# A change to a kernel

A Trainium2 kernel in Tile for eight cores. Each change is traced through the code before it is run; then its result is given, and at the end why.

## The inputs

From the reference program:

~~~python
D_MODEL = 1024
BATCH = 1
SEQ = 2048
DEPTH = 2
HEAD_DIM = 64
GRID_W = 64
NQ_A = 4
NKV_A = 2
NQ_B = 4
NKV_B = 2
NH_C = 4
NQ_D = 4
NKV_D = 2
DIFF_DIM = HEAD_DIM // 2
BRANCH_W = 4 * HEAD_DIM
D_MIX = 4 * BRANCH_W
D_IN = (2 * NQ_A + 2 * NKV_A) * HEAD_DIM + (2 * NQ_B + 2 * NKV_B) * HEAD_DIM + 4 * NH_C * HEAD_DIM + (2 * NQ_D + 2 * NKV_D) * 2 * DIFF_DIM
Q_BLOCK = 128
WINDOW = 128
NA_KH = 8
NA_KW = 16
ROPE_THETA = 10000.0
EPS = 1e-6
NEG_INF = -1e30
kernel_name = "hybrid_parallel_heads_encoder"
_drawn_inputs = setup_float32
def setup_float32(seed: int = 0) -> dict:
    key = jax.random.key(0)
    ks = jax.random.split(key, 14)
    f32 = jnp.float32
    nrm = lambda k, shp: jax.random.normal(k, shp, dtype=f32)
    return {
        "x": nrm(ks[0], (BATCH, SEQ, D_MODEL)),
        "norm_g": 1.0 + 0.02 * nrm(ks[1], (DEPTH, D_MODEL)),
        "w_in": nrm(ks[2], (DEPTH, D_MODEL, D_IN)) * D_MODEL ** -0.5,
        "w_out": nrm(ks[3], (DEPTH, D_MIX, D_MODEL)) * D_MIX ** -0.5,
        "qn_a": 1.0 + 0.02 * nrm(ks[4], (DEPTH, HEAD_DIM)),
        "kn_a": 1.0 + 0.02 * nrm(ks[5], (DEPTH, HEAD_DIM)),
        "sink_b": 0.5 * nrm(ks[6], (DEPTH, NQ_B)),
        "rpb_c": 0.1 * nrm(ks[7], (DEPTH, NH_C, 2 * NA_KH - 1, 2 * NA_KW - 1)),
        "lam_q1": 0.1 * nrm(ks[8], (DEPTH, DIFF_DIM)),
        "lam_k1": 0.1 * nrm(ks[9], (DEPTH, DIFF_DIM)),
        "lam_q2": 0.1 * nrm(ks[10], (DEPTH, DIFF_DIM)),
        "lam_k2": 0.1 * nrm(ks[11], (DEPTH, DIFF_DIM)),
        "subln_d": 1.0 + 0.02 * nrm(ks[12], (DEPTH, 2 * DIFF_DIM)),
        "final_g": 1.0 + 0.02 * nrm(ks[13], (D_MODEL,)),
    }
def setup_float32(seed=0):
    import zlib
    import numpy as np
    out = dict(_drawn_inputs(seed))
    spreads = {}
    factors = {'norm_g': 4.137,
     'qn_a': 8.0,
     'kn_a': 8.0,
     'sink_b': 8.0,
     'rpb_c': 8.0,
     'lam_k1': 4.473,
     'subln_d': 8.0,
     'final_g': 2.742}
    for name, (base, spread) in spreads.items():
        noise = np.random.default_rng([zlib.crc32(name.encode()), seed]).standard_normal(out[name].shape)
        drawn = base * np.exp(spread * noise) if base else spread * noise
        out[name] = __import__('jax').numpy.asarray(drawn.astype(out[name].dtype))
    for name, factor in factors.items():
        out[name] = (out[name] * factor).astype(out[name].dtype)
    return out
def setup_inputs():
    return {k: jnp.asarray(v).astype(jnp.bfloat16) for k, v in setup_float32(0).items()}
~~~

## The kernel

This version passes the check below. Parts that the changes do not touch are left out, as marked.

~~~python
import math
import numpy as np
import concourse.bass as bass
from concourse import mybir
AF = mybir.ActivationFunctionType
OP = mybir.AluOpType
AX = mybir.AxisListType
BF, F16, F32 = mybir.dt.bfloat16, mybir.dt.float16, mybir.dt.float32
S, D, HD = 2048, 1024, 64
EPS = 1e-6
RG = [list(range(8))]
MASKED = -1.0e30
# ... lines 13 to 50 left out
def kernel(tc, ins, outs):
    import ml_dtypes
    nc = tc.nc
    V, A, G, T = nc.vector, nc.scalar, nc.gpsimd, nc.tensor
# ... lines 55 to 60 left out
    gp = nc.dram_tensor("rpb_lin", [8, GLEN], BF)
    evb = nc.dram_tensor("evb", [8, 128, 2 * 768], F16)
    ET = mybir.EngineType
    LSTART = (10, 4)
    QROW = (0, 32, 96, 64)
    def bc(ap, shape):
        return ap.to_broadcast(shape)
    with (
        tc.sbuf_pool(name="const", bufs=1) as cst,
        tc.sbuf_pool(name="work", bufs=2) as wk,
        tc.psum_pool(name="ps", bufs=1) as ps,
        tc.manual_schedule(engines={ET.SP}),
    ):
        NB = {"T": 2, "S": 2, "acc": 1, "M": 1}
        def bank(tag, shape, dtype=F32, name=None):
            return ps.tile(shape, dtype, name=name or tag, tag=tag, bufs=NB[tag])
        rr = [0]
        cycle = ["TSTM"]
        def anybank(shape, dtype, name):
# ... lines 80 to 89 stand in the diff
            return g_
        ng = load_gain(ins["norm_g"][0])
        wtiles = {}
        loaded = []
        wall = [None, 0]
        def load_w(l, names):
            if "ka" in names:
                wall[:] = [cst.tile([128, 8 * 3328], BF, name="wall", tag="W"), 0]
            for g in names:
# ... lines 99 to 101 left out
                loaded.append(nc.sync.dma_start(out=w, in_=ins["w_in"][l][:, o:o + n].rearrange("(k p) c -> p k c", p=128)))
                wtiles[g] = w
        def load_wo(l):
            w = cst.tile([128, 8, D], BF, name="wo", tag="wo")
            nc.sync.dma_start(out=w[:], in_=ins["w_out"][l].rearrange("(k p) c -> p k c", p=128))
# ... lines 107 to 109 left out
        rope = cst.tile([128, 2, 320], F32, name="rope")
        nc.sync.dma_start(out=rope[:], in_=rope_d[bass.ds(pid * 256, 256), :].rearrange("(t p) c -> p t c", p=128))
        def bload(name, n):
            t_ = cst.tile([128, n], BF, name=name + "_b")
            src = ins[name]
            src = src[:] if len(src.shape) == 1 else src.rearrange("l n -> (l n)")
# ... lines 116 to 120 left out
        def late_loads(after):
            w0 = len(loaded)
            load_w(0, names[6:])
            for d in loaded[w0:]:
                tc.add_manual_dep(d.ins, after.ins.name, mybir.DependencyInfo(mybir.DependencyClass.Sync, mybir.DependencyReason.DATA), reason="exchange first")
            m = cst.tile([128, 2, 1152], BF, name="mask")
            nc.sync.dma_start(out=m[:], in_=mask_d[bass.ds(pid, 1)].rearrange("o p t c -> p (o t) c"))
            return m
        ident = cst.tile([128, 128], F16, name="ident")
        G.memset(ident[:], 0.0)
        G.affine_select(out=ident[:], in_=ident[:], pattern=[[-1, 128]], compare_op=OP.not_equal, fill=1.0, base=0, channel_multiplier=1)
        flip = cst.tile([128, 128], BF, name="flip")
        G.memset(flip[:], 0.0)
        G.affine_select(out=flip[:], in_=flip[:], pattern=[[1, 128]], compare_op=OP.not_equal, fill=8.0, base=-127, channel_multiplier=1)
        one1 = cst.tile([128, 1], F16, name="one1")
        G.memset(one1[:], 1.0)
        mhalf = cst.tile([128, 8], F32, name="mhalf")
        G.memset(mhalf[:], -0.5)
        def rsqrt(out, ss, n, width):
# ... lines 140 to 149 stand in the diff
            V.memset(ktok[t][:], 0.0)
            for o in (64, 128 + 32, 256, 256 + 96):
                V.memset(ktok[t][:, o:o + 1], 1.0)
            QA[t] = cst.tile([128, 4, 128], F16, name=f"QA{t}")
# ... lines 154 to 161 stand in the diff
            for i, (gain, sc) in enumerate(((qn, 0.125), (kn, 1.0))):
                g_ = gain[:, l * 64:(l + 1) * 64]
                V.scalar_tensor_tensor(tab[:, :, 2 * i, :], rope[:, :, 0:64], sc, bc(g_.unsqueeze(1), [128, 2, 64]), op0=OP.mult, op1=OP.mult)
                gv = g_.rearrange("p (u two h) -> p u two h", two=2, h=16)
                for t in range(2):
# ... lines 167 to 172 left out
        dq = cst.tile([128, 2, 64], F32, name="dq")
        nlam = cst.tile([128, 2], F32, name="nlam")
        gsub = {}
        sink = cst.tile([128, 8], F32, name="sink")
        def small_consts(lq1, lk1, lq2, lk2, subln, sinkb):
            lt = wk.tile([128, 2, 64], F32, name="lt", tag="rt1")
            le = cst.tile([128, 2, 2], F32, name="le")
            V.tensor_mul(lt[:, 0, :], lq1[:], lk1[:])
            V.tensor_mul(lt[:, 1, :], lq2[:], lk2[:])
            V.reduce_sum(le[:], lt[:].rearrange("p i (l d) -> p i l d", l=2), axis=AX.X)
# ... lines 183 to 199 left out
        def bias_rows(l):
            r = cst.tile([128, 4, 896], BF, name="biasr", tag="biasr")
            for hd in range(4):
                nc.sync.dma_start(out=r[:, hd, :], in_=bass.AP(gp, (l * 4 + hd) * GLEN + GOFF - 384 - 127, [[1, 128], [1, 896]]))
            biasr[0] = r
        hT = {}
        gate = {}
        qs1, qs2 = {}, {}
        mix = {}
        last = {}
        def norm_rstd(x):
            junk = wk.tile([128, D], BF, name="junk", tag="mT", bufs=1)
            ss = wk.tile([128, 2], F32, name="ss", tag="ss")
            for i in range(2):
                c = slice(i * 512, i * 512 + 512)
                A.activation(junk[:, c], x[:, c], AF.Square, accum_out=ss[:, i:i + 1])
            r = wk.tile([128, 1], F32, name="rstd", tag="rstd")
            t_ = wk.tile([128, 1], F32, name="rsq", tag="rsq", bufs=4)
            G.tensor_tensor(t_[:], ss[:, 0:1], ss[:, 1:2], op=OP.add)
            last["pow"] = rsqrt(r[:], t_[:], D, 1)
            return r
# ... lines 221 to 227 stand in the diff
                last["h"] = V.scalar_tensor_tensor(h[:, c], x[:, c], r[:], ng[:, c], op0=OP.mult, op1=OP.mult)
                pt = anybank([128, 4, 128], F16, "hTp")
                for k in range(4):
                    T.transpose(pt[:, k, :], h[:, (4 * i + k) * 128:(4 * i + k + 1) * 128], ident[:])
                A.activation(o[:, 4 * i:4 * i + 4, :], pt[:], AF.Copy)
            hT[t] = o
            yield
        def proj(t, g):
            n = GROUPS[g][1]
            p = anybank([128, n], F32, "z_" + g)
            for k in range(8):
                last["z"] = T.matmul(p[:], lhsT=hT[t][:, k, :], rhs=wtiles[g][:, k, :], start=(k == 0), stop=(k == 7))
            return p
        def rot(z, ctab, stab, units, half):
            w = units * 2 * half
            m = ctab.shape[1] // (2 * half)
            t1 = wk.tile([128, 256], F32, name="rt1", tag="rt1")
            t2 = wk.tile([128, 256], F32, name="rt2", tag="rt2")
            nrep = units // m
            V.tensor_tensor(t1[:, 0:w].rearrange("p (r c) -> p r c", r=nrep), z.rearrange("p (r c) -> p r c", r=nrep),
                            bc(ctab.unsqueeze(1), [128, nrep, m * 2 * half]), op=OP.mult)
            zv = z.rearrange("p (u two h) -> p u two h", two=2, h=half)
            tv = t2[:, 0:w].rearrange("p (u two h) -> p u two h", two=2, h=half)
            for hf in range(2):
# ... lines 252 to 254 left out
                else:
                    sv = bc(stab.rearrange("p (m two h) -> p m two h", two=2, h=half)[:, :, hf, :].unsqueeze(1), [128, nrep, m, half])
# ... lines 257 to 260 left out
        def head_rs(z, nh):
            sq = wk.tile([128, 256], F32, name="sq", tag="th")
            A.activation(sq[:, 0:nh * 64], z, AF.Square)
            ss = wk.tile([128, 4], F32, name="hss", tag="hss")
            V.reduce_sum(ss[:, 0:nh], sq[:, 0:nh * 64].rearrange("p (h d) -> p h d", d=64), axis=AX.X)
            r = wk.tile([128, 4], F32, name="hrs", tag="hrs")
            last["hrs"] = rsqrt(r[:, 0:nh], ss[:, 0:nh], 64, nh)
            return r[:, 0:nh]
        def tp(dst, src, eng=None):
            p = anybank([128, len(src), 128], F16, "tp")
            for i, s_ in enumerate(src):
                last["tp"] = T.transpose(p[:, i, :], s_, ident[:])
            return (eng or V.tensor_copy)(dst, p[:])
        def kv_steps(l, t):
# ... lines 275 to 281 stand in the diff
            for h in range(2):
# ... lines 283 to 313 stand in the diff
            rs = head_rs(z[:], 4)
            last["QD"] = last["hrs"]
            a, b = rot(z[:], at[l][:, t, 0, :], at[l][:, t, 1, :], 8, 16)
            V.tensor_add(a, a, b)
            for kv in range(2):
                V.tensor_tensor(QA[t][:, 2 * kv:2 * kv + 2, kv * 64:kv * 64 + 64], a.rearrange("p (h d) -> p h d", d=64)[:, 2 * kv:2 * kv + 2, :],
                                bc(rs[:, 2 * kv:2 * kv + 2].unsqueeze(2), [128, 2, 64]), op=OP.mult)
            yield
            z = proj(t, "qd")
            a, b = rot(z[:], dq[:, t, 0:32], dq[:, t, 32:64], 8, 16)
            av, bv = (v.rearrange("p (kv g c x) -> p kv g c x", kv=2, g=2, c=2) for v in (a, b))
            for u in range(4):
                last["dq"] = (G if t else V).tensor_add(QD[t][:, :, u % 2, QROW[u]:QROW[u] + 32], av[:, u // 2, :, u % 2, :], bv[:, u // 2, :, u % 2, :])
            yield
            q1 = cst.tile([128, 8, 128], F16, name=f"qT{t}", tag=f"qT{t}")
            last["q1"] = tp(q1[:], [QA[t][:, i, :] for i in range(4)] + [QD[t][:, i // 2, i % 2, :] for i in range(4)])
            qs1[t] = q1
            yield
        def q2_steps(l, t):
            z = proj(t, "qb")
            qb = wk.tile([128, 2, 2, 64], F16, name="qcb", tag="q16", bufs=2)
# ... lines 335 to 358 left out
        def gather(dst, src, stream):
            with tc.collective(replica_groups=RG, shared_outs=[dst], sems=1, stream=stream) as cc:
                (recv,) = cc.sems
                inc = cc.remote_dma_broadcast_einops(dst, src, remote_sem=recv, repeat="R p f -> S p R f")
                cc.wait_inc(recv, inc, acquire=[dst])
# ... lines 364 to 370 left out
        def local_head(l, t, isb, head):
# ... lines 372 to 385 left out
            sm = wk.tile([128, 768], F32, name="sm", tag="sm", bufs=2)
            nc_ = nb // 3
            for c in range(nc_):
                sp = bank("S", [128, 384], F32, "Sl")
# ... lines 390 to 414 left out
            rl = wk.tile([128, 1], F32, name="rl", tag="rl", bufs=3)
# ... lines 416 to 419 left out
            for b in range(nb):
                T.matmul(pv[:], lhsT=pts[:, b * 128:(b + 1) * 128], rhs=wtile[:, b0 + b, voff:voff + 64],
                         start=(b == 0), stop=(b == nb - 1))
            V.scalar_tensor_tensor(mix[t][:, bi, head * 64:(head + 1) * 64], pv[:], rl[:],
                                   gate[t][:, bi, head * 64:(head + 1) * 64], op0=OP.mult, op1=OP.mult)
            yield
        def local_steps(l, t, ahead=2):
            todo = [local_head(l, t, isb, hd) for isb in (True, False) for hd in range(4)]
            fly = []
            while todo or fly:
                if todo and len(fly) < ahead:
                    fly.append(todo.pop(0))
                for g_ in list(fly):
                    if next(g_, "end") == "end":
# ... lines 434 to 446 stand in the diff
                            r, lh, ko = slice(kv * 64, kv * 64 + 64), 2 * kv + g, kv * 128
                        else:
# ... lines 449 to 455 stand in the diff
                for kv, o in enumerate((64, 32)):
                    V.tensor_reduce(QA[t][:, 2 * kv:2 * kv + 2, o], mx[:, :, kv, :], axis=AX.X, op=OP.max, negate=True)
                srcs = [QA[t][:, n, :] for n in range(4)]
            else:
                o, st = ((32, 32), (0, 96))[b]
                V.tensor_reduce(QD[t][:, :, b, o:o + st + 1:st], mx[:, :, :, 0:nj], axis=AX.X, op=OP.max, negate=True)
                srcs = [QD[t][:, g, b, :] for g in range(2)]
            def fin():
                qt = wk.tile([128, 4, 128], F16, name="qaug", tag="qaug", bufs=3)
                p = bank("M", [128, 4, 128], F16, "tpq")
                for n, s_ in enumerate(srcs):
                    T.transpose(p[:, n, :], s_, ident[:])
                V.tensor_copy(qt[:, 0:len(srcs)], p[:, 0:len(srcs)])
# ... lines 469 to 478 stand in the diff
            mo = mix[t][:, gi, :].rearrange("p (h d) -> p h d", d=64)
            gg = gate[t][:, gi, :].rearrange("p (h d) -> p h d", d=64)
            def nb_(r):
                return bc(r[:].unsqueeze(2), [128, 4, 64])
            if kind == "a":
                eng.tensor_tensor(ac[:, :, 0:64], ac[:, :, 0:64], nb_(rl), op=OP.mult)
                eng.tensor_tensor(mo, ac[:, :, 0:64], gg, op=OP.mult)
                final()
            elif kind == "d0":
                lm = wk.tile([128, 2], F32, name="lmx", tag="lmx")
                V.reduce_max(lm[:, 0:1], ac[:, :, 64], axis=AX.X)
                eng.tensor_tensor(ac[:, :, 0:64], ac[:, :, 0:64], nb_(rl), op=OP.mult)
                accs[t] = (ac, lm)
                final()
            else:
                o, lm = accs[t]
                V.reduce_max(lm[:, 1:2], ac[:, :, 64], axis=AX.X)
                V.tensor_scalar(rl[:], rl[:], nlam[:, l:l + 1], None, op0=OP.mult)
                V.tensor_reduce(lm[:, 0:1], lm[:], axis=AX.X, op=OP.max)
                big = wk.tile([128, 1], F16, name="big", tag="big")
                V.tensor_scalar(big[:], lm[:, 0:1], 1.0e30, None, op0=OP.is_gt)
                eng.tensor_tensor(ac[:, :, 0:64], ac[:, :, 0:64], nb_(rl), op=OP.mult)
                eng.tensor_add(o[:, :, 0:64], o[:, :, 0:64], ac[:, :, 0:64])
                eng.tensor_mul(ac[:, :, 0:64], o[:, :, 0:64], o[:, :, 0:64])
                ss = wk.tile([128, 4], F32, name="ssd", tag="ssd")
                rs = wk.tile([128, 4], F32, name="rsd", tag="rsd")
                fp = bank("M", [1, 1], F32, "fp")
                T.matmul(fp[:], lhsT=big[:], rhs=one1[:], start=True, stop=True)
                fi = wk.tile([1, 1], mybir.dt.int32, name="fi", tag="fi")
                V.tensor_copy(fi[:], fp[:])
                flags[t] = fi
                def rest():
                    V.reduce_sum(ss[:], ac[:, :, 0:64], axis=AX.X)
                    rsqrt(rs[:], ss[:], 64, 4)
                    eng.tensor_mul(o[:, :, 0:64], o[:, :, 0:64], gg)
# ... lines 514 to 546 stand in the diff
                yield
        qaug = {}
        done_units = [0]
# ... lines 550 to 580 stand in the diff
        zero = cst.tile([128, 128], F16, name="zero")
        G.memset(zero[:], 0.0)
        def fallback(l, t):
# ... lines 584 to 590 stand in the diff
            ac = [fbs[:, n * 260:n * 260 + 260].rearrange("p (h x) -> p h x", x=65) for n in range(2)]
            qt = fbs[:, 520:648].bitcast(F16).rearrange("p (g x) -> p g x", g=2)
            mx, mj = (fbs[:, 648 + 4 * n:652 + 4 * n].rearrange("p (g kv) -> p g kv", g=2) for n in range(2))
            rl, ss, rs = (fbs[:, 664 + 4 * n:668 + 4 * n] for n in range(3))
            q1 = qs1[t]
            acc = sps[0][:, 0:260]
            o, w = ac[0][:, :, 0:64], ac[1][:, :, 0:64]
            mo = mix[t][:, 3, :].rearrange("p (h d) -> p h d", d=64)
            gg = gate[t][:, 3, :].rearrange("p (h d) -> p h d", d=64)
            def nb_(r):
                return bc(r.unsqueeze(2), [128, 4, 64])
# ... lines 602 to 638 stand in the diff
                    if b:
                        V.tensor_scalar(rl, rl, nlam[:, l:l + 1], None, op0=OP.mult)
                    V.tensor_tensor(ac[b][:, :, 0:64], ac[b][:, :, 0:64], nb_(rl), op=OP.mult)
                    if b:
                        V.tensor_add(o, o, w)
                        V.tensor_mul(w, o, o)
                        V.reduce_sum(ss, w, axis=AX.X)
                        G.tensor_scalar(rs, ss, 1.0 / 64, EPS, op0=OP.mult, op1=OP.add)
                        G.tensor_tensor(rs, rs, mhalf[:, 0:4], op=OP.pow)
                        V.tensor_mul(o, o, gg)
                        V.tensor_tensor(mo, o, nb_(rs), op=OP.mult)
        def out_steps(t, wo, parts=((6, 7, 2, 3, 4, 5, 0, 1),), wait=None):
            mT = wk.tile([128, 8, 128], F16, name="mT", tag="mT", bufs=1)
            mf = mix[t][:].rearrange("p a b -> p (a b)")
            pn = [None, None]
            for i, ks in enumerate(parts):
                while wait and not wait(i):
                    yield
                p = bank("M", [128, len(ks), 128], F16, "tp")
                for n, k in enumerate(ks):
                    T.transpose(p[:, n, :], mf[:, k * 128:(k + 1) * 128], ident[:])
                lo = 8 * i // len(parts) if len(parts) == 1 else (0, 6)[i]
                V.tensor_copy(mT[:, lo:lo + len(ks), :], p[:])
                yield
                for n in range(2):
                    if i == 0:
                        pn[n] = bank("S", [128, 512], F32, "op")
                    for m, k in enumerate(ks):
                        T.matmul(pn[n][:], lhsT=mT[:, lo + m, :], rhs=wo[:, k, n * 512:(n + 1) * 512],
                                 start=(i == 0 and m == 0), stop=(i == len(parts) - 1 and m == len(ks) - 1))
                    if i == len(parts) - 1:
                        xs = x32[t][:, n * 512:(n + 1) * 512]
                        V.tensor_add(xs, pn[n][:], xs)
                    yield
        og = [None]
        ov = outs[0][0].rearrange("(r t p) d -> t p r d", t=2, p=128)
# ... lines 675 to 681 stand in the diff
                og[0] = cst.tile([128, 2, 8 * D], BF, name="og", tag="W")
            ogs = [og[0][:, t, i * 8 * n:(i + 1) * 8 * n].rearrange("p (r c) -> p r c", r=8) for i in range(parts)]
            for i in range(parts):
                c = slice(i * n, (i + 1) * n)
                V.scalar_tensor_tensor(y[:, c], x32[t][:, c], r[:], fg[:, c], op0=OP.mult, op1=OP.mult)
                gather(ogs[i], y[:, i * n:(i + 1) * n], f"out{i}")
            for i in range(parts):
                nc.sync.dma_start(out=ov[t][:, :, i * n:(i + 1) * n], in_=ogs[i])
            yield
        def run(*gens):
            gens = list(gens)
            while gens:
                for g_ in list(gens):
                    if next(g_, "end") == "end":
                        gens.remove(g_)
        def chain(*gens):
            for g_ in gens:
                yield from g_
        def behind(key, gen):
            while True:
                with tc.issue_after(last[key].ins):
                    if next(gen, "end") == "end":
                        return
                yield
# ... lines 706 to 725 stand in the diff
                    V.tensor_scalar(dq[:], rope[:, :, 256:320], 32 ** -0.5, None, op0=OP.mult)
                (lq1, lk1, lq2, lk2), subln, sinkb = smalls
            if l == 0:
# ... lines 729 to 751 stand in the diff
            wo = load_wo(l)
            if l == 0:
                while 0 not in qaug:
                    next(ss_)
                next(ts_)
# ... lines 757 to 766 stand in the diff
            def tail_of_first():
                while not (0 in ldone and 0 in checked):
                    yield
                yield from out_steps(0, wo)
                if l == 0:
                    build_at(1)
# ... lines 773 to 778 stand in the diff
                if l == 0:
                    load_w(1, names)
                nxt_gain.append(load_gain(ins["norm_g"][1] if l == 0 else ins["final_g"][:]))
                yield
            local = chain(local_steps(l, 0), call(ldone.append, 0), local_steps(l, 1), call(ldone.append, 1))
            fillers = chain(fillers, next_loads(), tail_of_first())
            streams = {"t": ts_, "s": ss_, "f": fillers, "l": local}
            rnd = 0
            since = [0, 0]
            while streams:
                for k in list(streams):
                    if k == "l" and (rnd < LSTART[l] or since[0] >= 4 and 0 not in checked):
                        continue
                    for _ in range(2 if k == "l" and rnd % 2 else 1):
                        if k in streams and next(streams[k], "end") == "end":
                            del streams[k]
                            if k == "t":
                                lb[0] = "T"
                for t in range(2):
                    since[t] += done_units[0] >= 3 * t + 2
                    if t not in checked and since[t] >= (8, 3)[t] and (t == 0 or "f" not in streams and "l" not in streams or "t" not in streams):
                        checked.append(t)
                        fallback(l, t)
                        if t == 1:
                            streams["o"] = out_steps(1, wo, ((6, 7, 2, 3, 4, 5), (0, 1)), lambda i: i == 0 and "l" not in streams or done_units[0] >= 6)
# ... lines 804 to 813 stand in the diff
~~~

## The check

Each version is built for the chip and then run in the instruction-level simulator with its race detector on. The run must end, and the outputs must be finite and agree with the reference within bounds. A version can fail by a data race, a semaphore race, a deadlock, NaN or inf, wrong values, a read of memory that it has not written, or a refusal by the build. The simulator fills memory that was never written with NaN and refuses most reads of bytes that still belong to an earlier tile. Tile gives a tile its slot at its first write; tiles of one tag take their slots in the order in which the code first writes them, while other ready work may be reordered; a deadlock over slots is found when the kernel is built.

## Change 1, to the kernel above

~~~diff
--- before.py
+++ after.py
@@ -80,10 +80,11 @@
             rr[0] += 1
             return bank(cycle[0][rr[0] % len(cycle[0])], shape, dtype, name)
         xb = {}
+        xbb = cst.tile([128, 2, D], BF, name="xbb", tag="evE1")
         x32 = {}
         for t in range(2):
-            xb[t] = wk.tile([128, D], BF, name="xb", tag="h", bufs=3)
-            nc.scalar.dma_start(out=xb[t][:], in_=ins["x"][0, t * 128:(t + 1) * 128, :])
+            xb[t] = xbb[:, t, :]
+            nc.scalar.dma_start(out=xb[t], in_=ins["x"][0, t * 128:(t + 1) * 128, :])
         def load_gain(src):
             g_ = cst.tile([128, D], BF, name="gain", tag="gain")
             nc.sync.dma_start(out=g_[:], in_=src.partition_broadcast(128))
@@ -140,10 +141,10 @@
             t_ = wk.tile([128, 8], F32, name="rsq", tag="rsq", bufs=4)
             G.tensor_scalar(t_[:, 0:width], ss, 1.0 / n, EPS, op0=OP.mult, op1=OP.add)
             return G.tensor_tensor(out, t_[:, 0:width], mhalf[:, 0:width], op=OP.pow)
-        payk = cst.tile([128, 2, 384], F16, name="payk")
-        payv = cst.tile([128, 2, 260], F16, name="payv")
-        paybll = cst.tile([128, 2, 768], F16, name="paybll")
-        G.memset(payv[:], 1.0)
+        pay = [cst.tile([128, 644], F16, name=f"pay{t}") for t in range(2)]
+        V.memset(pay[0][:], 1.0)
+        G.memset(pay[1][:], 1.0)
+        payb = [None]
         ktok, QA, QD = {}, {}, {}
         for t in range(2):
             ktok[t] = cst.tile([128, 384], F16, name=f"ktok{t}")
@@ -154,8 +155,7 @@
             QD[t] = cst.tile([128, 2, 2, 128], F16, name=f"QD{t}")
             V.memset(QA[t][:], 0.0)
             V.memset(QD[t][:], 0.0)
-        ev = cst.tile([128, 16, 384], F16, name="ev")
-        vv = cst.tile([128, 16, 260], F16, name="vv")
+        EV = {}
         at = {}
         def build_at(l):
             tab = cst.tile([128, 2, 4, 64], F32, name="atab", tag="atab")
@@ -221,7 +221,7 @@
         def make_h(t, x, ng):
             r = norm_rstd(x)
             yield
-            h = wk.tile([128, D], F16, name="h", tag="h", bufs=3)
+            h = wk.tile([128, D], F16, name="h", tag="h", bufs=2)
             o = cst.tile([128, 8, 128], F16, name=f"hT{t}", tag=f"hT{t}")
             for i in range(2):
                 c = slice(i * 512, i * 512 + 512)
@@ -275,7 +275,7 @@
             kt = ktok[t]
             z = proj(t, "ka")
             rs = head_rs(z[:, 0:128], 2)
-            A.activation(payv[:, t, 0:130].rearrange("p (u c) -> p u c", c=65)[:, :, 0:64],
+            A.activation(pay[t][:, 384:514].rearrange("p (u c) -> p u c", c=65)[:, :, 0:64],
                          z[:, 128:256].rearrange("p (u c) -> p u c", c=64), AF.Copy, scale=0.5)
             a, b = rot(z[:, 0:128], at[l][:, t, 2, :], at[l][:, t, 3, :], 4, 16)
             V.tensor_add(a, a, b)
@@ -283,31 +283,33 @@
                 G.tensor_tensor(kt[:, h * 192:h * 192 + 64], a[:, h * 64:h * 64 + 64], bc(rs[:, h:h + 1], [128, 64]), op=OP.mult)
             yield
             z = proj(t, "kd")
-            A.activation(payv[:, t, 130:260].rearrange("p (u c) -> p u c", c=65)[:, :, 0:64],
+            A.activation(pay[t][:, 514:644].rearrange("p (u c) -> p u c", c=65)[:, :, 0:64],
                          z[:, 128:256].rearrange("p (u c) -> p u c", c=64), AF.Copy)
             c, d = rot(z[:, 0:128], rope[:, t, 256:288], rope[:, t, 288:320], 4, 16)
             for u, dst in enumerate((128, 288, 96, 320)):
                 V.tensor_add(kt[:, dst:dst + 32], c[:, u * 32:u * 32 + 32], d[:, u * 32:u * 32 + 32])
             yield
         def kv_tp(t):
-            return tp(payk[:, t, :].rearrange("p (a b) -> p a b", a=3), [ktok[t][:, i * 128:(i + 1) * 128] for i in range(3)])
+            return tp(pay[t][:, 0:384].rearrange("p (a b) -> p a b", a=3), [ktok[t][:, i * 128:(i + 1) * 128] for i in range(3)])
         def kvb_steps(l, t):
+            if t == 0:
+                payb[0] = wk.tile([128, 2, 768], F16, name="payb", tag="sm", bufs=2)
             z = proj(t, "kb")
-            A.activation(paybll[:, t, 128:256], z[:, 128:256], AF.Copy, scale=0.5)
+            A.activation(payb[0][:, t, 128:256], z[:, 128:256], AF.Copy, scale=0.5)
             kb = wk.tile([128, 128], F16, name="kb16", tag="k16")
             a, b = rot(z[:, 0:128], rope[:, t, 128:192], rope[:, t, 192:256], 2, 32)
             V.tensor_add(kb[:], a, b)
             yield
             z = proj(t, "kc")
-            A.activation(paybll[:, t, 512:768], z[:, 256:512], AF.Copy, scale=0.5)
+            A.activation(payb[0][:, t, 512:768], z[:, 256:512], AF.Copy, scale=0.5)
             kc = wk.tile([128, 256], F16, name="kc16", tag="kc16")
             A.activation(kc[:], z[:, 0:256], AF.Copy)
             yield
             p = anybank([128, 3, 128], F16, "tp")
             for i, s_ in enumerate((kb[:], kc[:, 0:128], kc[:, 128:256])):
                 T.transpose(p[:, i, :], s_, ident[:])
-            V.tensor_copy(paybll[:, t, 0:128], p[:, 0, :])
-            V.tensor_copy(paybll[:, t, 256:512], p[:, 1:3, :].rearrange("p a b -> p (a b)"))
+            V.tensor_copy(payb[0][:, t, 0:128], p[:, 0, :])
+            V.tensor_copy(payb[0][:, t, 256:512], p[:, 1:3, :].rearrange("p a b -> p (a b)"))
             yield
         def q1_steps(l, t):
             z = proj(t, "qa")
@@ -434,13 +436,13 @@
                         fly.remove(g_)
                 yield
         UNITS = [(t, k) for t in range(2) for k in ("d0", "d1", "a")]
-        def s_unit(t, kind, exact, emit):
+        def s_unit(l, t, kind, exact, emit):
             q1 = qs1[t]
             b = None if kind == "a" else int(kind[1])
             nj = 4 if exact else 1
             mx = wk.tile([128, 2, 2, 4], F32, name="mx", tag="mx")
             for j in range(nj):
-                kts = slice(4 * j, 4 * j + 4) if exact else slice(1, 16, 4)
+                src, kts = ("EEOO"[j], slice(4 * (j % 2), 4 * (j % 2) + 4)) if exact else ("E", slice(0, 8, 2))
                 for g in range(2):
                     for kv in range(2):
                         if b is None:
@@ -449,7 +451,7 @@
                             u = 2 * kv + b
                             r, lh, ko = slice(QROW[u], QROW[u] + 32), 4 + 2 * g + b, (128, 256, 0, 256)[u]
                         sp = bank("S", [128, 512])
-                        T.matmul(sp[:].rearrange("p (b c) -> p b c", c=128), lhsT=q1[r, lh, :], rhs=ev[r, kts, ko:ko + 128], start=True, stop=True)
+                        T.matmul(sp[:].rearrange("p (b c) -> p b c", c=128), lhsT=q1[r, lh, :], rhs=EV[l, src][r, kts, ko:ko + 128], start=True, stop=True)
                         V.reduce_max(mx[:, g, kv, j:j + 1], sp[:], axis=AX.X)
                     yield
             if b is None:
@@ -469,10 +471,18 @@
                 return qt
             emit(fin)
         accs = {}
+        parts = {}
         flags = {}
-        def post(l, t, kind, acc, eng, later, final):
-            ac = wk.tile([128, 4, 65], F32, name="ac", tag="ac", bufs=3)
-            V.tensor_copy(ac[:], acc[:])
+        def post(l, t, kind, half, acc, eng, later, final):
+            if half == "O":
+                ac = parts.pop(kind)
+                V.tensor_add(ac[:], ac[:], acc[:])
+            else:
+                ac = wk.tile([128, 4, 65], F32, name="ac", tag="ac", bufs=3)
+                V.tensor_copy(ac[:], acc[:])
+            if half == "E":
+                parts[kind] = ac
+                return
             rl = wk.tile([128, 4], F32, name="rla", tag="rla", bufs=3)
             V.reciprocal(rl[:], ac[:, :, 64])
             gi = 0 if kind == "a" else 3
@@ -514,33 +524,35 @@
                     G.tensor_tensor(mo, o[:, :, 0:64], nb_(rs), op=OP.mult)
                     final()
                 later(rest)
-        def t_unit(t, kind, qt, lag, pend, fin):
+        def t_unit(l, t, kind, half, qt, lag, pend, fin):
             b = None if kind == "a" else int(kind[1])
             holder = []
-            for s in range(8):
+            kts = [EV[l, c][:, j, :] for c in half or "EO" for j in range(8)]
+            ns = len(kts) // 2
+            for s in range(ns):
                 tt = bank("T", [128, 2, 2, 2, 128])
                 jobs = []
                 for m in range(2):
-                    kt = 2 * s + m
+                    kt = kts[2 * s + m]
                     for kv in range(2):
                         if b is None:
-                            last["T"] = T.matmul(tt[:, m, kv], lhsT=ev[:, kt, kv * 128:kv * 128 + 128], rhs=qt[:, 2 * kv:2 * kv + 2, :], start=True, stop=True)
-                            jobs += [((m * 2 + kv) * 256 + g * 128, 2 * kv + g, kt, kv * 65) for g in range(2)]
+                            last["T"] = T.matmul(tt[:, m, kv], lhsT=kt[:, kv * 128:kv * 128 + 128], rhs=qt[:, 2 * kv:2 * kv + 2, :], start=True, stop=True)
+                            jobs += [((m * 2 + kv) * 256 + g * 128, 2 * kv + g, kt, 384 + kv * 65) for g in range(2)]
                         else:
                             r = slice(kv * 64, kv * 64 + 64)
                             ko = 256 if b else (128, 0)[kv]
-                            last["T"] = T.matmul(tt[:, kv, m], lhsT=ev[r, kt, ko:ko + 128], rhs=qt[r, 0:2, :], start=True, stop=True)
-                            jobs += [((kv * 2 + m) * 256 + g * 128, 2 * kv + g, kt, 130 + kv * 65) for g in range(2)]
-                p = wk.tile([128, 1024], F16 if b is None else BF, name="pT", tag="pT", bufs=lag + 2)
+                            last["T"] = T.matmul(tt[:, kv, m], lhsT=kt[r, ko:ko + 128], rhs=qt[r, 0:2, :], start=True, stop=True)
+                            jobs += [((kv * 2 + m) * 256 + g * 128, 2 * kv + g, kt, 514 + kv * 65) for g in range(2)]
+                p = wk.tile([128, 1024], F16 if b is None else BF, name="pT", tag="pT", bufs=lag + 1)
                 A.activation(p[:], tt[:].rearrange("p n a b c -> p (n a b c)"), AF.Exp)
                 def doav(p=p, jobs=jobs, s=s):
                     if s == 0:
                         holder.append(bank("acc", [128, 4, 65]))
                     for n, (off, ac, kt, vo) in enumerate(jobs):
-                        T.matmul(holder[0][:, ac, :], lhsT=p[:, off:off + 128], rhs=vv[:, kt, vo:vo + 65],
-                                 start=(s == 0 and n == 0), stop=(kt == 15), skip_group_check=True)
+                        T.matmul(holder[0][:, ac, :], lhsT=p[:, off:off + 128], rhs=kt[:, vo:vo + 65],
+                                 start=(s == 0 and n == 0), stop=(s == ns - 1 and n >= len(jobs) - 4), skip_group_check=True)
                 pend.append(doav)
-                if s == 7:
+                if s == ns - 1:
                     pend.append(lambda: fin(holder[0]))
                 while len(pend) > lag:
                     pend.pop(0)()
@@ -550,31 +562,34 @@
         avq = []
         LAG = 2
         tcur = [0]
-        def s_stream():
+        def s_stream(l):
             box = []
             def take():
                 while len(qaug) >= tcur[0] + 2:
                     yield
                 qaug[len(qaug)] = box.pop(0)()
             for i, (t, kind) in enumerate(UNITS):
-                while t not in qs1:
+                while t not in qs1 or kind == "a" and l not in kv_all:
                     yield
-                for _ in s_unit(t, kind, kind == "a", box.append):
+                for _ in s_unit(l, t, kind, kind == "a", box.append):
                     if box:
                         yield from take()
                     yield
             yield
             yield from take()
+        kv_all = []
         def t_stream(l):
-            for i, (t, kind) in enumerate(UNITS):
-                while i not in qaug:
+            units = [(0, 0, "d0", "E"), (1, 0, "d1", "E"), (0, 0, "d0", "O"), (1, 0, "d1", "O")]
+            units += [(i, *UNITS[i], None) for i in range(2, len(UNITS))]
+            for i, t, kind, half in units:
+                while i not in qaug or half != "E" and (l not in kv_all or t not in gate):
                     yield
-                tcur[0] = i
+                tcur[0] = max(tcur[0], i)
                 last = i == len(UNITS) - 1
                 def final():
                     done_units[0] += 1
-                yield from t_unit(t, kind, qaug[i], LAG, avq,
-                                  lambda acc, t=t, kind=kind, last=last: post(l, t, kind, acc, V if last else G, lambda f: avq.insert(2, f), final))
+                yield from t_unit(l, t, kind, half, qaug[i], LAG, avq,
+                                  lambda acc, t=t, kind=kind, half=half, last=last: post(l, t, kind, half, acc, V if last else G, lambda f: avq.insert(2, f), final))
             while avq:
                 avq.pop(0)()
                 yield
@@ -584,7 +599,6 @@
             fv = nc.values_load(flags[t][0:1, 0:1], min_val=0, max_val=256)
             fbs = wk.tile([128, 768], F32, name="fbs", tag="sm", bufs=2)
             evt = wk.tile([128, 2, 644], F16, name="evs", tag="sm", bufs=2)
-            evs, vvs = evt[:, :, 0:384], evt[:, :, 384:644]
             fbp = wk.tile([128, 1024], BF, name="fbp", tag="mT", bufs=1)
             tt, mp = bank("T", [128, 2, 2, 2, 128]), bank("M", [128, 2, 128], F16)
             sps = [bank("S", [128, 512]) for _ in range(2)]
@@ -602,37 +616,38 @@
             with tc.If(fv != 0):
                 for b in range(2):
                     V.memset(mx, -3.0e38)
-                    with tc.For_i(0, 16, 2) as j:
-                        V.tensor_copy(evs, ev[:, bass.ds(j, 2), :])
-                        for g in range(2):
-                            for kv in range(2):
-                                u = 2 * kv + b
-                                r, ko = slice(QROW[u], QROW[u] + 32), (128, 256, 0, 256)[u]
-                                T.matmul(sps[kv][:, 0:256].rearrange("p (b c) -> p b c", c=128), lhsT=q1[r, 4 + 2 * g + b, :],
-                                         rhs=evs[r, :, ko:ko + 128], start=True, stop=True)
-                                V.reduce_max(mj[:, g, kv:kv + 1], sps[kv][:, 0:256], axis=AX.X)
-                        V.tensor_tensor(mx, mx, mj, op=OP.max)
+                    for half in "EO":
+                        with tc.For_i(0, 8, 2) as j:
+                            V.tensor_copy(evt[:], EV[l, half][:, bass.ds(j, 2), :])
+                            for g in range(2):
+                                for kv in range(2):
+                                    u = 2 * kv + b
+                                    r, ko = slice(QROW[u], QROW[u] + 32), (128, 256, 0, 256)[u]
+                                    T.matmul(sps[kv][:, 0:256].rearrange("p (b c) -> p b c", c=128), lhsT=q1[r, 4 + 2 * g + b, :],
+                                             rhs=evt[r, :, ko:ko + 128], start=True, stop=True)
+                                    V.reduce_max(mj[:, g, kv:kv + 1], sps[kv][:, 0:256], axis=AX.X)
+                            V.tensor_tensor(mx, mx, mj, op=OP.max)
                     c0, st = ((32, 32), (0, 96))[b]
                     V.tensor_scalar(QD[t][:, :, b, c0:c0 + st + 1:st], mx, -1.0, None, op0=OP.mult)
                     for g in range(2):
                         T.transpose(mp[:, g, :], QD[t][:, g, b, :], ident[:])
                     V.tensor_copy(qt, mp[:])
                     T.matmul(acc, lhsT=zero[:], rhs=ktok[t][:, 0:260], start=True, stop=False, skip_group_check=True)
-                    with tc.For_i(0, 16, 2) as s:
-                        V.tensor_copy(evs, ev[:, bass.ds(s, 2), :])
-                        V.tensor_copy(vvs, vv[:, bass.ds(s, 2), :])
-                        for m in range(2):
-                            for kv in range(2):
-                                r = slice(kv * 64, kv * 64 + 64)
-                                ko = 256 if b else (128, 0)[kv]
-                                T.matmul(tt[:, kv, m], lhsT=evs[r, m, ko:ko + 128], rhs=qt[r, :, :], start=True, stop=True)
-                        A.activation(fbp[:], tt[:].rearrange("p n a b c -> p (n a b c)"), AF.Exp)
-                        for n in range(8):
-                            kv, m, g = n // 4, n // 2 % 2, n % 2
-                            h = 2 * kv + g
-                            T.matmul(acc[:, h * 65:h * 65 + 65], lhsT=fbp[:, n * 128:n * 128 + 128],
-                                     rhs=vvs[:, m, 130 + kv * 65:195 + kv * 65],
-                                     start=False, stop=False, skip_group_check=True)
+                    for half in "EO":
+                        with tc.For_i(0, 8, 2) as s:
+                            V.tensor_copy(evt[:], EV[l, half][:, bass.ds(s, 2), :])
+                            for m in range(2):
+                                for kv in range(2):
+                                    r = slice(kv * 64, kv * 64 + 64)
+                                    ko = 256 if b else (128, 0)[kv]
+                                    T.matmul(tt[:, kv, m], lhsT=evt[r, m, ko:ko + 128], rhs=qt[r, :, :], start=True, stop=True)
+                            A.activation(fbp[:], tt[:].rearrange("p n a b c -> p (n a b c)"), AF.Exp)
+                            for n in range(8):
+                                kv, m, g = n // 4, n // 2 % 2, n % 2
+                                h = 2 * kv + g
+                                T.matmul(acc[:, h * 65:h * 65 + 65], lhsT=fbp[:, n * 128:n * 128 + 128],
+                                         rhs=evt[:, m, 514 + kv * 65:579 + kv * 65],
+                                         start=False, stop=False, skip_group_check=True)
                     T.matmul(acc, lhsT=zero[:], rhs=ktok[t][:, 0:260], start=False, stop=True, skip_group_check=True)
                     V.tensor_copy(ac[b], acc.rearrange("p (h x) -> p h x", x=65))
                     V.reciprocal(rl, ac[b][:, :, 64])
@@ -675,7 +690,7 @@
         def final_steps(t, fg):
             r = norm_rstd(x32[t][:])
             yield
-            y = wk.tile([128, D], BF, name="y", tag="h", bufs=3)
+            y = wk.tile([128, D], BF, name="y", tag="h", bufs=2)
             parts = 1 if t == 0 else 2
             n = D // parts
             if og[0] is None:
@@ -706,20 +721,39 @@
         def call(fn, *a):
             fn(*a)
             yield
-        ev_ap = ev[:].rearrange("p (r t) f -> p r (t f)", t=2)
-        vv_ap = vv[:].rearrange("p (r t) f -> p r (t f)", t=2)
         evb_ap = evb[:].rearrange("r p f -> p r f")
-        run(make_h(0, xb[0][:], ng), make_h(1, xb[1][:], ng))
+        def gather_kv(l, half):
+            if half == "E":
+                EV[l, "E"] = cst.tile([128, 8, 644], F16, name=f"evE{l}", tag=f"evE{l}")
+            else:
+                EV[l, "O"] = cst.tile([128, 8, 644], F16, name="evO", tag="evO")
+            gather(EV[l, half][:], pay["EO".index(half)][:], half)
+            if half == "O":
+                kv_all.append(l)
+        def begin(l):
+            qaug.clear()
+            tcur[0] = 0
+            flags.clear()
+            gate.clear()
+            done_units[0] = 0
+            cycle[0] = "SM"
+            return s_stream(l), t_stream(l)
+        def first_half(ss_, ts_, n=16):
+            for _ in range(n):
+                next(ss_)
+                next(ts_)
+                yield
+        run(make_h(0, xb[0], ng), make_h(1, xb[1], ng))
         with tc.issue_after(last["h"].ins):
             build_at(0)
         run(kv_steps(0, 0))
+        kv_tp(0)
+        gather_kv(0, "E")
+        run(kv_steps(0, 1))
         for l in range(2):
-            run(kv_steps(l, 1))
             if l == 0:
-                kv_tp(0)
-            done = kv_tp(1)
-            gather(ev_ap, payk[:].rearrange("p t f -> p (t f)"), "k")
-            gather(vv_ap, payv[:].rearrange("p t f -> p (t f)"), "v")
+                done = kv_tp(1)
+                gather_kv(l, "O")
             if l == 0:
                 mask = late_loads(done)
                 with tc.issue_after(last["h"].ins):
@@ -729,23 +763,18 @@
                 run(q1_steps(l, 0))
             run(kvb_steps(l, 0))
             run(kvb_steps(l, 1))
-            gather(evb_ap, paybll[:].rearrange("p t f -> p (t f)"), "local")
+            gather(evb_ap, payb[0][:].rearrange("p t f -> p (t f)"), "local")
             if l == 0:
                 with tc.issue_after(last["QD"].ins), tc.issue_after(last["dq"].ins):
                     small_consts(lq1, lk1, lq2, lk2, subln, sinkb)
                     for t in range(2):
                         x32[t] = cst.tile([128, D], F32, name=f"x32{t}")
-                        G.tensor_copy(x32[t][:], xb[t][:])
+                        G.tensor_copy(x32[t][:], xb[t])
                     bias_table()
             for t in range(2):
                 mix[t] = cst.tile([128, 4, 256], F16, name=f"mix{t}", tag=f"mix{t}")
-            qaug.clear()
-            tcur[0] = 0
-            flags.clear()
-            gate.clear()
-            done_units[0] = 0
-            cycle[0] = "SM"
-            ss_, ts_ = s_stream(), t_stream(l)
+            if l == 0:
+                ss_, ts_ = begin(l)
             ldone = []
             bias_rows(l)
             windows()
@@ -757,10 +786,6 @@
                 fillers = chain(behind("T", chain(q2_steps(l, 0), g_steps(l, 0))), q1_steps(l, 1), q2_steps(l, 1), g_steps(l, 1))
             else:
                 run(q2_steps(l, 0))
-                with tc.issue_after(last["z"].ins):
-                    while 0 not in qaug:
-                        next(ss_)
-                next(ts_)
                 fillers = behind("T", chain(g_steps(l, 0), q1_steps(l, 1), q2_steps(l, 1), g_steps(l, 1)))
             checked = []
             nxt_gain = []
@@ -773,6 +798,8 @@
                     yield from make_h(0, x32[0][:], nxt_gain[0])
                     yield from kv_steps(1, 0)
                     kv_tp(0)
+                    gather_kv(1, "E")
+                    yield from q1_steps(1, 0)
                 else:
                     yield from final_steps(0, nxt_gain[0])
             def next_loads():
@@ -804,10 +831,15 @@
                 rnd += 1
             lb[0] = "M"
             cycle[0] = "TSTM"
-            for t in range(2):
-                qs1.pop(t)
-                qs2.pop(t)
+            qs1.pop(1)
+            qs2.clear()
             if l == 0:
-                run(make_h(1, x32[1][:], nxt_gain[0]), q1_steps(1, 0))
+                ss_, ts_ = begin(1)
+                def second_half():
+                    yield from make_h(1, x32[1][:], nxt_gain[0])
+                    yield from kv_steps(1, 1)
+                    kv_tp(1)
+                    gather_kv(1, "O")
+                run(second_half(), first_half(ss_, ts_))
             else:
                 run(final_steps(1, nxt_gain[0]))
~~~

### Trace

**1. Hunks in order.**
- `xbb` [128,2,1024] BF goes under const tag `evE1`; the two x loads write its halves.
- `payk`/`payv`/`paybll` become `pay[0]`, `pay[1]` [128,644] F16 and a `payb` tile under work tag `sm`.
- `ev`, `vv` become the dict `EV`: tags `evE0`, `evE1`, `evO`, each [128,8,644].
- Tag `h` drops from 3 to 2 slots.
- `kv_steps`, `kv_tp`, `kvb_steps` write the new payloads.
- `s_unit` samples from E.
- `post` and `t_unit` take halves, with partial sums in `parts`; `pT` drops from 4 to 3 slots.
- `s_stream` and `t_stream` gain waits on `kv_all` and `gate`.
- `fallback` loops over E and O.
- The driver adds `gather_kv`, `begin`, `first_half`, moves q1 and the E gather of layer 1 into layer 0's tail, and overlaps layer 1's second half.

**2. `xbb` under `evE1`.** Could remote data for layer 1 land on x that is still read? The readers are `make_h(0, xb[0], ng)`, `make_h(1, xb[1], ng)` and `G.tensor_copy(x32[t][:], xb[t])`. All are emitted in layer 0 before the streams start. `EV[1, "E"]` is created only in `tail_of_first`, after `out_steps(0, wo)`, which itself reads `x32[0]`. Peers write through `tc.collective(... shared_outs=[dst] ...)`; the existing `og` under tag `W` also enters a collective through a reused slot. The Trainium skill does not state the handshake. The local release precedes the acquisition by code order.

**3. Payload columns.** Is every one of the 644 columns written, with ones intact? Both tiles are memset to 1.0. `kv_tp` fills 0:384 (3×128). The activations write 384:514 and 514:644, viewed as 2×65, only 0:64 of each. Columns 448, 513, 578 and 643 stay 1.0. Readers use `384 + kv * 65` for kind a and `514 + kv * 65` for d; kv=1 gives 449:514 and 579:644. They agree, and the fallback's `514 + kv * 65:579 + kv * 65` matches.

The gather has src [128,644] and dst [128,8,644], the same p, R, f form as before.

**4. `payb` in `sm`.** 2×768×2 = 3072 bytes, equal to `sm`'s 768 fp32. Columns 0:128, 128:256, 256:512 and 512:768 are written for both t before `gather(evb_ap, ...)`. It is created when t == 0 and shared by t == 1. In layer 1 the earlier `sm` users, local heads and fallbacks among them, are all emitted before. No cycle is seen.

**5. Space.** Out: `payk` 1536, `payv` 1040, `paybll` 3072, `ev` 12288, `vv` 8320, one `h` 2048, one `pT` 2048, together 30352. In: `pay` 2576 and three EV tiles 30912, together 33488. Growth is 3136 bytes per partition. The total cannot be formed, because many tiles are in left-out lines.

**6. `pT` with lag + 1 = 3 slots.** At step i the pending list holds at most two doavs, i-2 and i-1, since `while len(pend) > lag` popped i-3 at step i-1. The new tile is the third, and its slot's former reader is already emitted. `avq.insert(2, f)` and `fin` only take places from doavs.

**7. Halves and PSUM.** E: `kts` has 8 entries, ns=4, s=0..3, pairs (0,1)…(6,7). None: 16 entries, ns=8. `start` falls on s==0, n==0; the PSUM page says that clears the bits of the bank, so the other three column groups overwrite first and then accumulate. `stop` falls on n=4..7 of the last step, which is m=1 for all four heads, each once. `acc` has one slot: d0E is copied out by `post` before d1E's first matmul, which follows it in `avq`. O does `V.tensor_add(ac[:], ac[:], acc[:])`, one PSUM input, which VectorE allows.

Both halves use the same `qaug[i]`, so the same shift; the sums add directly. `post` returns on E before touching `gate`, `mix` or `final`.

**8. `ac` (3) and `qaug` (3).** `ac`: d0, d1 and a of t=0 fill three slots; t=1's d0 needs one of them, and the last use of d0's and d1's is in `rest`, emitted two queue places after d1's post. `qaug`: order 0E, 1E, 0O, 1O, 2. With `tcur = max(...)` at 1, qaug[2] may be taken (2 ≥ 3 is false), while qaug[3] is blocked (3 ≥ 3) until tcur is 2, after the O matmuls of 0 and 1 are emitted. Three slots suffice.

**9. Generator waits.** Can the streams starve? s: unit 0 yields twice; unit 1's first yield takes qaug[0]; unit 1's `fin` stays in `box` until unit a's first yield, which needs `l in kv_all`. In layer 0 that is appended before `begin(0)`. In layer 1 `second_half` appends it and depends on neither stream. `first_half` makes exactly 16 calls, then ends; neither generator is exhausted, since unit 3 needs `qs1[1]`, popped until layer 1's fillers. O waits for `gate[0]`, set by g_steps in the fillers, which do not wait on t before `tail_of_first`. Unit 2's qaug waits for `q1_steps(l, 1)`, also in the fillers. All advance.

**10. Early `q1_steps(1, 0)`.** It rewrites `QA[0]`, `QD[0]` and tile `qT0`. Readers of the old ones: s_units of t=0 and `fallback(0, 0)`. The tail begins only with `0 in checked`, at least 8 rounds after d1's `final`, when t is already in unit 2, so its qaug exists; then out, make_h and kv steps pass. `qs1.pop(1)` keeps the new `qs1[0]`, which `s_stream(1)` reads. Weights come from `load_w(1, names)` in `next_loads`, earlier in the chain.

**11. S and M slots against `out_steps(1)` in two parts.** It holds both S slots between parts. If the longer filler still ran then, its S and M tiles could sit between the parts and block. "o" starts when f and l are gone, or t is gone. t has 48 steps in layer 0; the filler starts its tail near round 28 and needs about ten more. It should finish first, though yield counts of left-out generators make this an estimate.

**12. Overlap at the boundary.** `begin(1)` sets cycle "SM". z tiles are read before their next yield, S tiles of `s_unit` for d0 and d1 depend on E, and E on no peer's O; those of kind a read O too, but are emitted only after this core's own `gather_kv(1, "O")`, so cores likely cannot wait in a ring. `evO` is rewritten after `fallback(0, 1)` was emitted. `h` with two slots: h0, h1, h0, h1, y0, y1, each released before its successor.

**13. Sampling and fallback.** E `slice(0, 8, 2)` gives 4 tiles, matching [128,512]. It is only a shift; a sum above 1e30 is still flagged by `is_gt` 1e30, since the sum of E and O stays in column 64. The fallback copies all 644 columns of `evt` before reading them.

**14. Weighing.** No fault is met on the printed lines. Remaining risks: 3 KiB of SBUF growth, slot order in step 11, and the remote write into `evE1`. The last is the riskiest new access; it is closed by `G.tensor_copy(x32[t][:], xb[t])` standing before the tail's `gather_kv(1, "E")` with `shared_outs=[dst]`. The forecast is a pass.

Verdict before the run: it passes the check (chance of passing: 79 in 100).

### Result

The version passed the check.

## Why change 1 passed

A near version produced NaN or inf:

~~~text
concourse.bass_interp.WorkerFailure: Worker process crashed during simulation: 1 (exit code 1), 2 (exit code 1), 3 (exit code 1), 5 (exit code 1), 6 (exit code 1), 7 (exit code 1), 8 (exit code 1)
Worker 1 raised bass_rust.NonfiniteError: the PE array's copy of I-2542's weights has 9 nonfinite elements, 0.054931640625%
(The other workers' errors are in this exception's `raised`, and on stderr.)
~~~

From that version to this one (the hunks that bear on the fault; 5 others are left out):

~~~diff
--- before.py
+++ after.py
@@ -452,5 +452,5 @@
                             r, lh, ko = slice(QROW[u], QROW[u] + 32), 4 + 2 * g + b, (128, 256, 0, 256)[u]
                         sp = bank("S", [128, 512])
-                        T.matmul(sp[:].rearrange("p (b c) -> p b c", c=128), lhsT=q1[r, lh, :], rhs=EV[src][r, kts, ko:ko + 128], start=True, stop=True)
+                        T.matmul(sp[:].rearrange("p (b c) -> p b c", c=128), lhsT=q1[r, lh, :], rhs=EV[l, src][r, kts, ko:ko + 128], start=True, stop=True)
                         V.reduce_max(mx[:, g, kv, j:j + 1], sp[:], axis=AX.X)
                     yield
@@ -525,8 +525,8 @@
                     final()
                 later(rest)
-        def t_unit(t, kind, half, qt, lag, pend, fin):
+        def t_unit(l, t, kind, half, qt, lag, pend, fin):
             b = None if kind == "a" else int(kind[1])
             holder = []
-            kts = [EV[c][:, j, :] for c in half or "EO" for j in range(8)]
+            kts = [EV[l, c][:, j, :] for c in half or "EO" for j in range(8)]
             ns = len(kts) // 2
             for s in range(ns):
@@ -725,8 +725,8 @@
         def gather_kv(l, half):
             if half == "E":
-                EV["E"] = cst.tile([128, 8, 644], F16, name=f"evE{l}", tag=f"evE{l}")
-            elif l == 0:
-                EV["O"] = cst.tile([128, 8, 644], F16, name="evO")
-            gather(EV[half][:], pay["EO".index(half)][:], half)
+                EV[l, "E"] = cst.tile([128, 8, 644], F16, name=f"evE{l}", tag=f"evE{l}")
+            else:
+                EV[l, "O"] = cst.tile([128, 8, 644], F16, name="evO", tag="evO")
+            gather(EV[l, half][:], pay["EO".index(half)][:], half)
             if half == "O":
                 kv_all.append(l)
~~~

The easiest place to break is layer 0's tail. `tail_of_first` calls `gather_kv(1, "E")` while the layer 0 streams may still have t=1 units left to emit. `s_unit` and `fallback` look `EV` up as they emit, and `t_unit` once, when its unit starts.

Here they ask for `EV[l, src]` and `EV[l, c]` with their own l, so layer 0 keeps the tile of tag `evE0`. Layer 1's keys go to `evE1`.

In the near version `EV["E"] = cst.tile(...)` rebinds the one name. Later layer 0 units then read layer 1's first half beside layer 0's "O" half. A shift taken from one set of keys can then meet scores from the other, so Exp can overflow.

The message fits: 9 of 128×128 = 16384 weights is 0.054931640625%, and `lhsT=p[:, off:off + 128]` has that size. The message names the instruction only as I-2542, not by its line; it is likely this matmul, perhaps kind a, whose `p` is F16.

The deciding rule comes from the code: a dictionary entry read at emission time gives the tile bound last. `cc.wait_inc` with `acquire=[dst]` makes this core's later reads of that tile wait until its data have arrived, but nothing there chooses the layer.

On a chip. No chip run of this version is shown, and a pass in the simulator leaves that open.

The trace in hindsight. The forecast was right. The deciding point got no step of its own: step 1 lists `evE0`, `evE1`, `evO`, and steps 2 and 10 treat the early tail for x, `QA`, `QD` and `qT0`, but none asks which E tile layer 0's t=1 units read after `gather_kv(1, "E")`. Step 14 ranks `evE1` as the riskiest access for x, not for this. Recounted: 30352 out, 33488 in, growth 3136 bytes; 48 steps of t (16 + 32).

The pass settles the doubts about space and slot order. Step 11's "near round 28" is an estimate, step 9 rests on the left-out `g_steps`, and step 2 leaves the handshake unstated.

To carry over. When a change starts the next layer's gather while this layer's generators still emit, check that no reader still to come looks up at emission a name that the early call rebinds; keying the buffer by layer, as here, ensures that.
